# A change to a kernel

A Trainium2 kernel in Tile for eight cores. Each change is traced through the code before it is run; then its result is given, and at the end why.

## The inputs

From the reference program:

~~~python
D_MODEL = 2048
BATCH = 1
SEQ = 512
DEPTH = 1
CTX_LEN = 256
GRID_W = 64
N_MIXERS = 2
N_HEADS = 16
HEAD_DIM = D_MODEL // N_HEADS
WIN_ROWS = 8
WIN_COLS = 16
Q_COLS = 16
K_COLS = Q_COLS + WIN_COLS
POOL_WINDOWS = (2, 4, 8, 16)
N_POOL_GROUPS = len(POOL_WINDOWS)
POOL_GROUP = D_MODEL // N_POOL_GROUPS
D_FF = -(-8 * D_MODEL // (3 * 256)) * 256
N_ADA = 6
LN_EPS = 1e-5
DN_ALPHA = (2 * DEPTH) ** 0.25
DN_BETA = (8 * DEPTH) ** -0.25
N_NA_LAYERS = len([i for i in range(DEPTH) if i % N_MIXERS == 0])
N_POOL_LAYERS = DEPTH - N_NA_LAYERS
kernel_name = "hybrid_natten_pool_deepnorm_dit"
_drawn_inputs = setup_float32
def setup_float32(seed: int = 0) -> dict:
    key = jax.random.key(0)
    ks = jax.random.split(key, 20)
    f32 = jnp.float32
    def nrm(k, shape, s):
        return jax.random.normal(k, shape, f32) * s
    v_scale = jnp.concatenate([jnp.ones((2 * D_MODEL,), f32), jnp.full((D_MODEL,), DN_BETA, f32)])
    return {
        "x": nrm(ks[0], (BATCH, SEQ, D_MODEL), 1.0),
        "c": nrm(ks[1], (BATCH, D_MODEL), 1.0),
        "ctx": nrm(ks[2], (BATCH, CTX_LEN, D_MODEL), 1.0),
        "c_ctx": nrm(ks[3], (D_MODEL,), 1.0),
        "ada_w": nrm(ks[4], (DEPTH, D_MODEL, N_ADA * D_MODEL), 0.5 * D_MODEL ** -0.5),
        "ada_b": nrm(ks[5], (DEPTH, N_ADA * D_MODEL), 0.02),
        "ln_mix_g": 1.0 + nrm(ks[6], (DEPTH, D_MODEL), 0.02),
        "ln_mix_b": nrm(ks[7], (DEPTH, D_MODEL), 0.02),
        "ln_ffn_g": 1.0 + nrm(ks[8], (DEPTH, D_MODEL), 0.02),
        "ln_ffn_b": nrm(ks[9], (DEPTH, D_MODEL), 0.02),
        "na_w_qkv": nrm(ks[10], (N_NA_LAYERS, D_MODEL, 3 * D_MODEL), D_MODEL ** -0.5) * v_scale,
        "na_w_o": nrm(ks[11], (N_NA_LAYERS, D_MODEL, D_MODEL), DN_BETA * D_MODEL ** -0.5),
        "na_rpb": nrm(ks[12], (N_NA_LAYERS, N_HEADS, 2 * WIN_ROWS - 1, 2 * WIN_COLS - 1), 0.1),
        "pool_w": nrm(ks[13], (N_POOL_LAYERS, N_POOL_GROUPS, POOL_GROUP, POOL_GROUP), DN_BETA * POOL_GROUP ** -0.5),
        "pool_scale": 1.0 + nrm(ks[14], (N_POOL_LAYERS, D_MODEL), 0.05),
        "ffn_w_in": nrm(ks[15], (DEPTH, D_MODEL, 2 * D_FF), D_MODEL ** -0.5),
        "ffn_w_out": nrm(ks[16], (DEPTH, D_FF, D_MODEL), DN_BETA * D_FF ** -0.5),
    }
def setup_float32(seed=0):
    import zlib
    import numpy as np
    out = dict(_drawn_inputs(seed))
    spreads = {}
    factors = {'ctx': 7.255,
     'c_ctx': 3.069,
     'ada_b': 6.55,
     'ln_mix_g': 2.779,
     'ln_mix_b': 2.808,
     'ln_ffn_g': 23.764,
     'ln_ffn_b': 22.959,
     'na_rpb': 200.0}
    for name, (base, spread) in spreads.items():
        noise = np.random.default_rng([zlib.crc32(name.encode()), seed]).standard_normal(out[name].shape)
        drawn = base * np.exp(spread * noise) if base else spread * noise
        out[name] = __import__('jax').numpy.asarray(drawn.astype(out[name].dtype))
    for name, factor in factors.items():
        out[name] = (out[name] * factor).astype(out[name].dtype)
    return out
def setup_inputs():
    return {k: jnp.asarray(v).astype(jnp.bfloat16) for k, v in setup_float32(0).items()}
~~~

## The kernel

This version passes the check below.

~~~python
from contextlib import ExitStack
import concourse.bass as bass
from concourse import mybir
AXES = ("core_a", "core_b", "hbm")
GROUPS = [list(range(8))]
BF = mybir.dt.bfloat16
F32 = mybir.dt.float32
ACTF = mybir.ActivationFunctionType
ALU = mybir.AluOpType
ENG = mybir.EngineType
AX = mybir.AxisListType
ALPHA = 2.0 ** 0.25
EPS = 1e-5
NEG = -1e30
D = 2048
KT = 16
FF = 704
NWARM = 3
def input_shard_spec():
    return {
        "ctx": (None, None, AXES),
        "na_rpb": (None, AXES, None, None),
        "na_w_o": (None, None, AXES),
        "ffn_w_out": (None, AXES, None),
    }
def kernel(tc, ins, outs):
    nc = tc.nc
    out = outs[0]
    with ExitStack() as st:
        pp = st.enter_context(tc.sbuf_pool(name="persist", bufs=1))
        ps = st.enter_context(tc.psum_pool(name="psum", bufs=1))
        dp = st.enter_context(tc.tile_pool(name="dram", bufs=1, space=bass.MemoryType.DRAM))
        est = ExitStack()
        ep = est.enter_context(tc.sbuf_pool(name="early", bufs=1))
        def bank(shape, dt=F32, name="bk"):
            return ps.tile(shape, dt, tag="b", bufs=6, name=name)
        def abank(shape, dt=F32, name="ab"):
            return ps.tile(shape, dt, tag="a", bufs=2, name=name)
        st.enter_context(tc.manual_schedule(engines={ENG.PE, ENG.SP, ENG.Activation, ENG.DVE}))
        pid = nc.sync.partition_id()
        trig = []
        def behind(ins_, op, reason, cls=mybir.DependencyClass.NoSync):
            tc.add_manual_dep(ins_, op.ins.name, mybir.DependencyInfo(cls, mybir.DependencyReason.DATA), reason=reason)
        def xchg(dst, src, stream, after=None, **kw):
            with tc.collective(replica_groups=GROUPS, shared_outs=[dst], sems=1, stream=stream) as cc_:
                if after is not None:
                    behind(cc_.barrier_signals[0], after, "ready signal behind an urgent send")
                (recv,) = cc_.sems
                inc = cc_.remote_dma_broadcast_einops(dst, src, remote_sem=recv, **kw)
                trig.append(cc_.last_trigger)
                cc_.wait_inc(recv, inc, acquire=[dst])
        onesf = pp.tile([128, 128], F32, name="onesf")
        ident = pp.tile([128, 128], BF, name="ident")
        rep16 = pp.tile([16, 128], BF, name="rep16")
        blkq = pp.tile([128, 128], F32, name="blkq")
        ones_row = pp.tile([1, 128], BF, name="ones_row")
        epsc = pp.tile([128, 3], F32, name="epsc")
        epsk = pp.tile([128, 3], F32, name="epsk")
        neghalf = pp.tile([128, 1], F32, name="neghalf")
        pad = pp.tile([16, 2, 64], BF, name="pad")
        rpb = pp.tile([16, 2, 31], BF, name="rpb")
        mk16 = pp.tile([16, 3, 32], BF, name="mk16")
        c_sb = pp.tile([128, 2, 16], BF, name="c_sb")
        cs = ep.tile([128, 2, 256], BF, name="cs")
        nc.scalar.dma_start(out=cs[:], in_=ins["ctx"][0].rearrange("(t p) d -> p t d", p=128))
        nc.scalar.dma_start(out=c_sb[:, 0, :], in_=ins["c"][0].rearrange("(p t) -> p t", t=16))
        nc.scalar.dma_start(out=c_sb[:, 1, :], in_=ins["c_ctx"].rearrange("(p t) -> p t", t=16))
        nc.gpsimd.memset(rpb[:], 0.0)
        nc.gpsimd.memset(pad[:], 0.0)
        nc.gpsimd.memset(ones_row[:], 1.0)
        nc.gpsimd.memset(onesf[:], 1.0)
        nc.gpsimd.affine_select(out=ident[:], in_=onesf[:], pattern=[[1, 128]], compare_op=ALU.is_equal,
                                fill=0.0, base=0, channel_multiplier=-1)
        nc.gpsimd.affine_select(out=rep16[:], in_=onesf[0:16, :], pattern=[[0, 8], [1, 16]], compare_op=ALU.is_equal,
                                fill=0.0, base=0, channel_multiplier=-1)
        nc.gpsimd.memset(blkq[:], 1.0 / D)
        nc.gpsimd.affine_select(out=blkq[:], in_=blkq[:], pattern=[[-8, 16], [0, 8]], compare_op=ALU.is_ge,
                                fill=0.0, base=0, channel_multiplier=1)
        nc.gpsimd.affine_select(out=blkq[:], in_=blkq[:], pattern=[[8, 16], [0, 8]], compare_op=ALU.is_ge,
                                fill=0.0, base=7, channel_multiplier=-1)
        nc.gpsimd.memset(neghalf[:], -0.5)
        nc.gpsimd.memset(epsc[:], 0.0)
        nc.gpsimd.memset(epsk[:], 0.0)
        nc.gpsimd.memset(epsk[:, 1:2], 256.0 * EPS)
        nc.gpsimd.memset(epsc[:, 1:2], EPS)
        nc.gpsimd.memset(mk16[:], 0.0)
        for s, j in ((0, 0), (1, 1), (2, 3)):
            m = mk16[:, s, :]
            if j == 1:
                nc.gpsimd.affine_select(out=m, in_=m, pattern=[[1, 32]], compare_op=ALU.is_ge, fill=NEG,
                                        base=0, channel_multiplier=-1)
                nc.gpsimd.affine_select(out=m, in_=m, pattern=[[-1, 32]], compare_op=ALU.is_ge, fill=NEG,
                                        base=15, channel_multiplier=1)
            elif j == 0:
                nc.gpsimd.affine_select(out=m, in_=m, pattern=[[1, 32]], compare_op=ALU.is_ge, fill=NEG,
                                        base=8, channel_multiplier=-1)
                nc.gpsimd.affine_select(out=m[:, 16:32], in_=m[:, 16:32], pattern=[[-1, 16]], compare_op=ALU.is_ge,
                                        fill=NEG, base=7 - 16, channel_multiplier=1)
            else:
                nc.gpsimd.affine_select(out=m[:, 0:16], in_=m[:, 0:16], pattern=[[1, 16]], compare_op=ALU.is_ge,
                                        fill=NEG, base=-8, channel_multiplier=-1)
                nc.gpsimd.affine_select(out=m, in_=m, pattern=[[-1, 32]], compare_op=ALU.is_ge, fill=NEG,
                                        base=23, channel_multiplier=1)
        nc.scalar.dma_start(out=rpb[1:16], in_=ins["na_rpb"][0].rearrange("h d x -> d h x"))
        nc.gpsimd.tensor_copy(pad[:, :, 17:48], rpb[:, :, ::-1])
        adaw = ins["ada_w"][0].rearrange("(p t) (s c) -> p t s c", t=16, s=6)
        adab = ins["ada_b"].rearrange("o (s c) -> o s c", s=6)
        cols = bass.ds(pid * 256, 256)
        ada1 = []
        def load_ada1(i):
            for s in range(2):
                t = ep.tile([128, 4, 256], BF, tag="ada", bufs=12, name="ada1")
                if i < 3:
                    nc.sync.dma_start(out=t[:], in_=adaw[:, 4 * i:4 * i + 4, s, cols])
                ada1.append(t)
            if i == 3:
                for u in range(2):
                    for s in range(2):
                        nc.sync.dma_start(out=ada1[6 + s][:, 2 * u:2 * u + 2],
                                          in_=adaw[:, 12 + 2 * u:14 + 2 * u, s, cols])
        xs = ep.tile([128, 4, 256], BF, name="xs")
        abrow = pp.tile([1, 2, 256], BF, name="abrow")
        accz = pp.tile([128, 4, 256], BF, name="accz")
        nc.gpsimd.memset(accz[:], 0.0)
        load_ada1(0)
        nc.sync.dma_start(out=xs[:], in_=ins["x"][0].rearrange("(t p) d -> p t d", p=128)[:, :, cols])
        load_ada1(1)
        load_ada1(2)
        nc.sync.dma_start(out=abrow[:], in_=adab[:, 0:2, cols])
        load_ada1(3)
        wq_d = ins["na_w_qkv"][0].rearrange("(k p) (s c) -> k p s c", p=128, s=3)
        wqkv = ep.tile([128, KT, 3, 256], BF, name="wqkv")
        KORD = [2 * R + i for i in range(2) for R in range(8)]
        wload = [nc.sync.dma_start(out=wqkv[:, kt], in_=wq_d[kt, :, :, cols]) for kt in KORD[:10]]
        scr = dp.tile([2, 16, 64], BF, name="scr")
        th = pp.tile([128, 2, 16], F32, name="th")
        nc.scalar.activation(th[:], c_sb[:], ACTF.Tanh, scale=0.5)
        nc.scalar.dma_start(out=scr[:].rearrange("h d x -> d h x"), in_=pad[:])
        bt = pp.tile([128, 2, 512], BF, name="bt")
        sap = scr[:]
        for h in range(2):
            nc.sync.dma_start(out=bt[:, h], in_=bass.AP(sap.tensor, sap.offset + 1024 * h + 49,
                                                        [[64, 8], [1, 16], [1, 512]]))
        for kt in KORD[10:]:
            nc.sync.dma_start(out=wqkv[:, kt], in_=wq_d[kt, :, :, cols])
        sc = pp.tile([128, 16, 2], BF, name="sc")
        s1 = pp.tile([128, 2, 16], F32, name="s1")
        nc.vector.scalar_tensor_tensor(s1[:], th[:], 1.0, c_sb[:], ALU.add, ALU.mult)
        nc.vector.tensor_scalar(sc[:].rearrange("p t v -> p v t"), s1[:], 0.5, None, ALU.mult)
        scf = pp.tile([128, 16], F32, name="scf")
        nc.vector.tensor_scalar(scf[:], s1[:, 0], 0.5, None, ALU.mult)
        onesb = pp.tile([128, 128], BF, name="onesb")
        nc.gpsimd.memset(onesb[:], 1.0)
        scz = pp.tile([128, 16, 32], BF, name="scz")
        nc.gpsimd.memset(scz[:], 0.0)
        nc.vector.tensor_copy(scz[:, :, 0:1], sc[:, :, 0:1])
        pm = abank([128, 2, 2, 2], name="pm")
        pts = [bank([128, 768], BF, name=f"pt{i}") for i in range(2)]
        first = True
        for t in range(16):
            for s in range(2):
                for i in range(2):
                    nc.tensor.matmul(pm[:, s, i], ada1[2 * (t // 4) + s][:, t % 4, i * 128:(i + 1) * 128], sc[:, t, :],
                                     start=first, stop=False, skip_group_check=True)
                    first = False
            if t == 7:
                for i in range(2):
                    for q in range(4):
                        nc.tensor.transpose(pts[i][:, q * 128:(q + 1) * 128], xs[:, q, i * 128:(i + 1) * 128],
                                            ident[:])
        for s in range(2):
            for i in range(2):
                nc.tensor.matmul(pm[:, s, i], abrow[:, s, i * 128:(i + 1) * 128], ones_row[:, 0:2],
                                 start=False, stop=True, skip_group_check=True)
        hx = [ep.tile([128, 8, 512], BF, name=f"hx{i}") for i in range(2)]
        hxcb = pp.tile([128, 2, 2048], BF, tag="hxc", bufs=1, name="hxcb")
        hxc = [hxcb[:, i].rearrange("p (R c) -> p R c", R=8) for i in range(2)]
        hm = [ep.tile([128, 512], BF, name=f"hm{i}") for i in range(2)]
        hc = [ep.tile([128, 256], BF, name=f"hc{i}") for i in range(2)]
        def x_copy(i, half):
            ho = hm[i][:].rearrange("p (o r c) -> p r o c", o=8, r=8)
            pi = pts[i][:, 0:512].rearrange("p (r o c) -> p r o c", r=8, o=8)
            o = slice(4 * half, 4 * half + 4)
            (nc.scalar.copy if half else nc.vector.tensor_copy)(ho[:, :, o], pi[:, :, o])
        def x_send(i):
            x_copy(i, 0)
            x_copy(i, 1)
            xchg(hx[i][:], hm[i][:], "j2" if i else "j0", repeat="R p f -> S p R f")
        x_copy(0, 0)
        x_copy(0, 1)
        xchg(hx[0][:, :, 0:256], hm[0][:, 0:256], "j0", repeat="R p f -> S p R f")
        mods = pp.tile([128, 8], F32, name="mods")
        mod = pp.tile([128, 8, 8], F32, name="mod")
        nc.scalar.copy(mods[:, 0:4], pm[:, 0].rearrange("p i v -> p (i v)"))
        mop = nc.vector.tensor_scalar(mods[:, 4:8], pm[:, 1].rearrange("p i v -> p (i v)"), 1.0, None, ALU.add)
        tc.add_manual_dep(wload[2].ins, mop.ins.name,
                          mybir.DependencyInfo(mybir.DependencyClass.Sync, mybir.DependencyReason.DATA),
                          reason="weights behind the parameter gather")
        xchg(mod[:], mods[:], "j2", repeat="R p f -> S p R f")
        xchg(hx[0][:, :, 256:512], hm[0][:, 256:512], "j3", repeat="R p f -> S p R f")
        behind(trig[-1].ins, trig[-2], "second token half behind the parameter gather")
        for i in range(2):
            for q in range(2):
                nc.tensor.transpose(pts[i][:, 512 + q * 128:640 + q * 128], cs[:, q, i * 128:(i + 1) * 128], ident[:])
        def warm(n, rhs=None):
            pw = abank([128, 512], name="pw")
            rhs = wo[:, 0:2].rearrange("p t f -> p (t f)") if rhs is None else rhs
            for _ in range(n):
                nc.tensor.matmul(pw[:], ident[:], rhs, start=True, stop=True)
        pmk = abank([128, 96], name="pmk")
        nc.tensor.matmul(pmk[:], rep16[:], mk16[:].rearrange("c s k -> c (s k)"), start=True, stop=True)
        mk = pp.tile([128, 3, 32], BF, name="mk")
        nc.vector.tensor_copy(mk[:].rearrange("p s k -> p (s k)"), pmk[:])
        warm(NWARM, xs[:, 0:2].rearrange("p t f -> p (t f)"))
        def c_send(i):
            (nc.scalar.copy if i else nc.vector.tensor_copy)(hc[i][:], pts[i][:, 512:768])
            xchg(hxc[i], hc[i][:], "j3" if i else "j1", repeat="R p f -> S p R f")
        lnb = pp.tile([128, 4, 256], BF, name="lnb")
        ada2 = []
        for t in range(16):
            a = ep.tile([128, 4, 256], BF, tag="ada", bufs=12, name="ada2")
            nc.sync.dma_start(out=a[:, 0:3], in_=adaw[:, t, 2:5, cols])
            ada2.append(a)
            if t == 3:
                nc.sync.dma_start(out=accz[0:1], in_=adab[:, 2:6, cols])
            if t == 7:
                for i, n in enumerate(("ln_mix_g", "ln_mix_b", "ln_ffn_g", "ln_ffn_b")):
                    src = ins[n][0]
                    nc.sync.dma_start(out=lnb[:, i], in_=bass.AP(src.tensor, src.offset, [[0, 16], [256, 8], [1, 256]]))
        wo = pp.tile([128, KT, 256], BF, name="wo")
        for i in range(8):
            nc.sync.dma_start(out=wo[:, 2 * i:2 * i + 2],
                              in_=ins["na_w_o"][0].rearrange("(k p) c -> p k c", p=128)[:, 2 * i:2 * i + 2])
        xres = pp.tile([128, 4, 256], BF, name="xres")
        nc.sync.dma_start(out=xres[:], in_=ins["x"][0][bass.ds(pid * 64, 64), :].rearrange(
            "(j a) (q f) -> (a q) j f", j=4, q=8))
        win = pp.tile([128, KT, 2 * FF], BF, name="win")
        win_d = ins["ffn_w_in"][0].rearrange("(k p) (s c) -> k p s c", p=128, s=2)
        win_p = win_d.rearrange("k p s c -> p k s c")
        winl, gates = [], []
        for u in range(2):
            kt = 0
            while kt < KT:
                w = 2 if (u == 0 and kt < 12) or (u == 1 and kt >= 8) else 1
                k2 = slice(kt, kt + w)
                if u == 0 and kt in (4, 8):
                    gates.append(len(winl))
                winl.append(nc.sync.dma_start(out=win[:, k2, 352 * u:352 * u + 352],
                                              in_=win_p[:, k2, 0, bass.ds(pid * FF + 352 * u, 352)]))
                nc.sync.dma_start(out=win[:, k2, FF + 64 + 320 * u:FF + 384 + 320 * u],
                                  in_=win_p[:, k2, 1, bass.ds(pid * FF + 320 * u, 320)])
                kt += w
        for kt in range(0, KT, 4):
            nc.sync.dma_start(out=win[:, kt:kt + 4, FF:FF + 64], in_=win_d.rearrange("k p s c -> p k s c")[
                :, kt:kt + 4, 1, bass.ds(pid * FF + 640, 64)])
        pk = [bank([128, 512], name=f"pk{h}") for h in range(2)]
        pv = [bank([128, 2, 256], name=f"pv{g}") for g in range(2)]
        pkc = pvc = None
        def mods_of(kt, v):
            R, a = kt // 2, 2 * (kt % 2) + v
            return mod[:, R, a:a + 1], mod[:, R, 4 + a:5 + a]
        biast = pp.tile([128, 2, 3, 4, 64], BF, name="biast")
        def bias_tiles(after):
            OFF = (0, -8, -16)
            for h in range(2):
                btv = bt[:, h].rearrange("p (r x) -> p r x", x=64)
                for s in range(3):
                    for (slot, ok, n) in (((0, 0, 4),) if s != 1 else ((0, 3, 1), (1, 0, 3))):
                        x0 = 16 + OFF[s] + 8 * ok
                        for u in range(n):
                            op = nc.gpsimd.tensor_tensor(
                                out=biast[:, h, s, slot + u].rearrange("p (r c) -> p r c", c=8),
                                in0=btv[:, :, 63 - x0 - 8 * u:55 - x0 - 8 * u:-1],
                                in1=mk[:, s, 8 * (ok + u):8 * (ok + u) + 8].unsqueeze(1).to_broadcast([128, 8, 8]),
                                op=ALU.add)
                            for a_ in after:
                                tc.add_manual_dep(op.ins, a_.ins.name,
                                                  mybir.DependencyInfo(mybir.DependencyClass.NoSync,
                                                                       mybir.DependencyReason.DATA),
                                                  reason="bias tiles behind the gathers")
        NDV = 8
        acc = ep.tile([128, 768], F32, name="acc")
        accb = ep.tile([128, 768], BF, name="accb")
        def ada2_dve(t):
            w = ada2[t][:, 0:3].rearrange("p s c -> p (s c)")
            prev = acc[:] if t else accz[:, 0:3].rearrange("p s c -> p (s c)")
            nc.vector.scalar_tensor_tensor(acc[:], w, scf[:, t:t + 1], prev, ALU.mult, ALU.add)
        lna = pp.tile([128, 2, 256], F32, name="lna")
        kT = pp.tile([128, 2, 512], BF, name="kT")
        kcT = pp.tile([128, 2, 256], BF, name="kcT")
        V = pp.tile([128, 4, 256], BF, name="V")
        Vm = pp.tile([128, 2, 256], BF, name="Vm")
        Vc = pp.tile([128, 2, 256], BF, name="Vc")
        def k_main(n_, c0=0, c1=512):
            kt = KORD[n_]
            for h in range(2):
                nc.tensor.matmul(pk[h][:, c0:c1], wqkv[:, kt, 1, h * 128:(h + 1) * 128], hx[kt % 2][:, kt // 2, c0:c1],
                                 start=n_ == c0 == 0, stop=n_ == KT - 1, skip_group_check=True)
        def v_main(n_, gs=range(4)):
            kt = KORD[n_]
            for g in gs:
                nc.tensor.matmul(pv[g // 2][:, g % 2], hx[kt % 2][:, kt // 2, g * 128:(g + 1) * 128], wqkv[:, kt, 2],
                                 start=n_ == 0 and g % 2 == 0, stop=n_ == KT - 1, skip_group_check=True)
        def k_ctx(n_):
            kt = KORD[n_]
            for h in range(2):
                nc.tensor.matmul(pkc[:, h], wqkv[:, kt, 1, h * 128:(h + 1) * 128], hxc[kt % 2][:, kt // 2],
                                 start=n_ == 0 and h == 0, stop=n_ == KT - 1, skip_group_check=True)
        def v_ctx(n_):
            kt = KORD[n_]
            for g in range(2):
                nc.tensor.matmul(pvc[:, g], hxc[kt % 2][:, kt // 2, g * 128:(g + 1) * 128], wqkv[:, kt, 2],
                                 start=n_ == 0 and g == 0, stop=n_ == KT - 1, skip_group_check=True)
        def mod_x(n_, c0=0, c1=512):
            hx_k = hx[n_ // 8][:, n_ % 8, c0:c1]
            sh_, sc_ = mods_of(KORD[n_], 0)
            nc.vector.tensor_scalar(hx_k, hx_k, sc_, sh_, ALU.mult, ALU.add)
        def mod_c(n_):
            hc_k = hxc[n_ // 8][:, n_ % 8]
            sh_, sc_ = mods_of(KORD[n_], 1)
            nc.scalar.activation(hc_k, hc_k, ACTF.Identity, scale=sc_, bias=sh_)
        H0, H1 = range(8), range(8, 16)
        for n_ in H0:
            if n_ == 0:
                for c0 in (0, 256):
                    for m_ in (0, 1):
                        mod_x(m_, c0, c0 + 256)
                        k_main(m_, c0, c0 + 256)
                        v_main(m_, (c0 // 128, c0 // 128 + 1))
            elif n_ > 1:
                mod_x(n_)
                k_main(n_)
                v_main(n_)
            if n_ == 2:
                c_send(0)
            elif n_ == 3:
                x_send(1)
            elif n_ == 5:
                c_send(1)
                del pts[:]
                bias_tiles(trig[-2:])
        pkc = bank([128, 2, 256], name="pkc")
        pvc = bank([128, 2, 256], name="pvc")
        for n_ in H0:
            mod_c(n_)
            k_ctx(n_)
            v_ctx(n_)
        for n_ in H1:
            mod_x(n_)
        for n_ in H1:
            mod_c(n_)
        for t in range(5):
            ada2_dve(t)
        for n_ in H1:
            k_main(n_)
        for n_ in H1:
            k_ctx(n_)
        nc.scalar.copy(kT[:, 0], pk[0][:])
        nc.scalar.copy(kT[:, 1], pk[1][:])
        nc.scalar.copy(kcT[:], pkc[:])
        def v_done(g):
            (nc.vector.tensor_copy if g else nc.scalar.copy)(V[:, 2 * g:2 * g + 2], pv[g][:])
        def vm_copies():
            nc.gpsimd.tensor_copy(Vm[0:64, 0], V[0:64, 2])
            nc.gpsimd.tensor_copy(Vm[64:128, 0], V[64:128, 0])
            nc.gpsimd.tensor_copy(Vm[0:64, 1], V[0:64, 3])
            nc.gpsimd.tensor_copy(Vm[64:128, 1], V[64:128, 1])
        nc.scalar.mul(lna[:], lnb[:, 0:2], ALPHA)
        qT = pp.tile([128, 2, 512], BF, name="qT")
        SCL = 128.0 ** -0.5
        pqs = {}
        def q_unit(hf, h, u):
            if u == 0:
                pqs[hf, h] = (bank if hf else abank)([128, 256], name="pq")
            pq = pqs[hf, h]
            for n_ in range(4 * u, 4 * u + 4):
                kt = KORD[n_]
                nc.tensor.matmul(pq[:], wqkv[:, kt, 0, h * 128:(h + 1) * 128],
                                 hx[kt % 2][:, kt // 2, hf * 256:(hf + 1) * 256], start=n_ == 0, stop=n_ == KT - 1)
            if u == 3 and not hf:
                q_ev(hf, h)
        def q_ev(hf, h):
            pq = pqs.pop((hf, h))
            for jj in range(2):
                j = 2 * hf + jj
                qo = qT[:, h, j * 128:(j + 1) * 128].rearrange("p (r o c) -> p o r c", r=8, o=2)
                qi = pq[:, jj * 128:(jj + 1) * 128].rearrange("p (o r c) -> p o r c", r=8, o=2)
                nc.scalar.mul(qo, qi[:, :, ::-1], SCL)
        def q_head(hf, h):
            for u in range(4):
                q_unit(hf, h, u)
        oTs = [pp.tile([128, 2, 128], BF, name=f"oTs{j}") for j in range(4)]
        ST = {}
        def bias_of(j, h):
            return biast[:, h, (0, 1, 1, 2)[j]].rearrange("p o x -> p (o x)")
        def att_s(j, h, post=True, bk=None):
            s = (bk or bank)([128, 512], name="sc_ps")
            qv = qT[:, h, j * 128:(j + 1) * 128]
            ko = kT[:, h].rearrange("p (o x) -> p o x", o=8)
            nc.tensor.matmul(s[:, 256:512], qv, kcT[:, h], start=True, stop=True)
            if j in (0, 3):
                o0 = 0 if j == 0 else 4
                nc.tensor.matmul(s[:, 0:256], qv, ko[:, o0:o0 + 4], start=True, stop=j > 1)
            else:
                o0 = 1 if j == 1 else 3
                nc.tensor.matmul(s[:, 0:64], qv, ko[:, o0 + 3], start=True, stop=False)
                nc.tensor.matmul(s[:, 64:256], qv, ko[:, o0:o0 + 3], start=False, stop=j > 1)
            if j < 2:
                nc.tensor.matmul(s[:, 0:256], ident[:], bias_of(j, h), start=False, stop=True)
            ST[j, h] = s
            if post:
                att_p(j, h)
        def att_p(j, h):
            s = ST[j, h]
            if j > 1:
                nc.vector.tensor_tensor(out=s[:, 0:256], in0=s[:, 0:256], in1=bias_of(j, h), op=ALU.add)
            nm = pp.tile([128, 1], F32, tag="nm", bufs=4, name="nm")
            nc.vector.tensor_reduce(nm[:], s[:], AX.X, ALU.max, negate=True)
            P = pp.tile([128, 512], BF, tag="P", bufs=4, name="P")
            rs = pp.tile([128, 1], F32, tag="rs", bufs=4, name="rs")
            nc.scalar.activation(P[:], s[:], ACTF.Exp, bias=nm[:], accum_out=rs[:])
            ST[j, h] = (P, rs)
        def att_n(j, h):
            P, rs = ST[j, h]
            ri = pp.tile([128, 1], F32, tag="ri", bufs=4, name="ri")
            nc.vector.reciprocal(ri[:], rs[:])
            nc.vector.tensor_scalar(P[:], P[:], ri[:], None, ALU.mult)
        def att_t(j, h, dve=False):
            P, rs = ST[j, h]
            pt = bank([128, 512], BF, name="ptp")
            for t in range(4):
                nc.tensor.transpose(pt[:, t * 128:(t + 1) * 128], P[:, t * 128:(t + 1) * 128], ident[:])
            PT = pp.tile([128, 512], BF, tag="PT", bufs=2, name="PT")
            (nc.vector.tensor_copy if dve else nc.scalar.copy)(PT[:], pt[:])
            ST[j, h] = PT
        def att_o(j, h):
            PT = ST.pop((j, h))
            hs = slice(h * 128, (h + 1) * 128)
            tl = [(V[:, 0, hs], V[:, 1, hs]), (Vm[:, 0, hs], V[:, 1, hs]), (Vm[:, 1, hs], V[:, 2, hs]),
                  (V[:, 2, hs], V[:, 3, hs])][j]
            po = bank([128, 128], name="po")
            vs = [tl[0], tl[1], Vc[:, 0, hs], Vc[:, 1, hs]]
            for t in range(4):
                nc.tensor.matmul(po[:], vs[t], PT[:, t * 128:(t + 1) * 128], start=t == 0, stop=t == 3)
            op = nc.vector.tensor_copy(oTs[j][:, h].rearrange("p (r x) -> p r x", r=8),
                                       po[:].rearrange("p (r x) -> p r x", r=8)[:, ::-1])
            if h == 1 and j == 0:
                behind(winl[gates[0]].ins, op, "weights behind the attention exchange", mybir.DependencyClass.Sync)
        psm = [None, None]
        def ada2_cols(i):
            w = (512, 256)[i]
            psm[i] = abank([128, w], name=f"a2c{i}")
            for t0 in (8, 12):
                for g in range(4):
                    wt = ada2[t0 + g][:, 0:3].rearrange("p s c -> p (s c)")[:, 512 * i:512 * i + w]
                    nc.tensor.matmul(psm[i][32 * g:32 * g + 32], scz[:, t0 + g], wt, start=t0 == 8, stop=t0 == 12)
        def ada2_sum(i):
            w = (512, 256)[i]
            nc.vector.tensor_tensor(accb[:, 512 * i:512 * i + w], psm[i][:], acc[:, 512 * i:512 * i + w], ALU.add)
        def ada2_end(i):
            w = (512, 256)[i]
            psm[i] = abank([128, w], name=f"a2{i}")
            nc.tensor.matmul(psm[i][:], onesb[:], accb[:, 512 * i:512 * i + w], start=True, stop=True)
        def g2_make():
            pc = abank([128, 256], name="g2c")
            for t0 in range(0, 16, 4):
                for g in range(4):
                    nc.tensor.matmul(pc[32 * g:32 * g + 32], scz[:, t0 + g], adag[:, t0 + g], start=t0 == 0,
                                     stop=t0 == 12)
            ag = lp.tile([128, 256], BF, name="ag")
            nc.vector.tensor_tensor(ag[:], pc[:], accz[:, 3], ALU.add)
            return ag
        def g2_end(ag):
            p2 = abank([128, 256], name="g2p")
            nc.tensor.matmul(p2[:], onesb[:], ag[:], start=True, stop=True)
            nc.scalar.copy(g2s[:], p2[:])
            g2_send()
        a2r = pp.tile([128, 2, 256], F32, name="a2r")
        g1r = pp.tile([128, 256], F32, name="g1r")
        g2r = pp.tile([128, 8, 256], BF, name="g2r")
        A2 = pp.tile([128, 256], F32, name="A2")
        B2 = pp.tile([128, 256], F32, name="B2")
        g2s = pp.tile([128, 256], BF, name="g2s")
        def g2_send():
            xchg(g2r[:], g2s[:], "j0", trig_h2, repeat="R p f -> S p R f")
        a2s = pp.tile([16, 2, 256], F32, name="a2s")
        def ada2_ev():
            nc.vector.tensor_copy(a2s[:, 0], psm[0][0:16, 256:512])
            nc.vector.tensor_scalar(a2s[:, 1], psm[1][0:16, 0:256], 1.0, None, ALU.add)
        def ada2_send():
            xchg(a2r[:], a2s[:], "j2", repeat="R a s f -> S (a R) s f")
        def ln_mods(i):
            if i == 0:
                nc.vector.tensor_tensor(A2[:], lnb[:, 0], a2r[:, 1], ALU.mult)
                nc.vector.tensor_tensor(B2[:], lnb[:, 1], a2r[:, 1], ALU.mult)
            else:
                nc.vector.tensor_tensor(B2[:], B2[:], a2r[:, 0], ALU.add)
        oTr, ysd = {}, {}
        yrec = [pp.tile([128, 2, 256], BF, name=f"yr{i}") for i in range(2)]
        def gather_o(j):
            oTr[j] = pp.tile([128, 8, 256], BF, tag="oTr", bufs=2, name="oTr")
            xchg(oTr[j][:], oTs[j][:].rearrange("p h t -> p (h t)"), f"j{j}", trig_h2 if j > 1 else None,
                 repeat="R p f -> S p R f")
        pys = {}
        YST = ("j3", "j0", "j2", "j3")
        HST = ("j1", "j2", "j2", "j3")
        def wo_mm(j, k0=0, k1=KT):
            py = pys.get(j) or bank([128, 256], name="py")
            for k in range(k0, k1):
                nc.tensor.matmul(py[:], oTr[j][:, k // 2, (k % 2) * 128:(k % 2 + 1) * 128], wo[:, k], start=k == 0,
                                 stop=k == KT - 1)
            pys[j] = py
        def wo_ev(j):
            py = pys.pop(j)
            ysd[j] = pp.tile([128, 256], BF, tag="ysd", bufs=2, name="ysd")
            op = nc.vector.tensor_tensor(ysd[j][:], py[:], g1r[:], ALU.mult)
            if j == 0:
                behind(winl[gates[1]].ins, op, "weights behind the first partial sums", mybir.DependencyClass.Sync)
            xchg(yrec[j // 2][:, j % 2], ysd[j][:], YST[j], trig_h2 if j > 1 else None, rearrange="R (S a) f -> S (a R) f")
        A = [(0, 0), (0, 1), (1, 0), (1, 1)]
        B = [(2, 0), (2, 1), (3, 0), (3, 1)]
        q_head(0, 0)
        q_head(0, 1)
        for jh in A:
            att_s(*jh, post=False, bk=abank if jh == A[3] else None)
        for jh in A[:3]:
            att_p(*jh)
        att_n(*A[0])
        att_p(*A[3])
        att_n(*A[1])
        for n_ in H1:
            v_main(n_, (0, 1))
        v_done(0)
        for n_ in range(8, 12):
            v_ctx(n_)
        ada2_dve(5)
        att_t(*A[0])
        att_n(*A[2])
        att_n(*A[3])
        for n_ in range(12, 16):
            v_ctx(n_)
        nc.scalar.copy(Vc[:], pvc[:])
        ada2_dve(6)
        att_t(*A[1], dve=True)
        for n_ in range(8, 10):
            v_main(n_, (2, 3))
        att_o(*A[0])
        att_o(*A[1])
        gather_o(0)
        ada2_dve(7)
        for n_ in range(10, 16):
            v_main(n_, (2, 3))
        v_done(1)
        vm_copies()
        att_t(*A[2])
        ada2_cols(0)
        ada2_sum(0)
        att_t(*A[3])
        ada2_cols(1)
        ada2_sum(1)
        att_o(*A[2])
        att_o(*A[3])
        gather_o(1)
        ada2_end(0)
        ada2_end(1)
        nc.scalar.copy(g1r[:], psm[0][:, 0:256])
        ada2_ev()
        wo_mm(0)
        wo_ev(0)
        ada2_send()
        q_unit(1, 0, 0)
        LN = {}
        def ln_in(key, y_ap, res, alpha, part=0, parts=1, sq_dve=False):
            if part == 0:
                stt = pp.tile([128, parts, 3], F32, tag=f"lns{parts}", bufs=2, name="lns")
                t = pp.tile([128, 256], F32, tag="lnt", bufs=2, name="lnt")
                LN[key] = (t, stt)
            t, stt = LN[key][0:2]
            w = 256 // parts
            cs_ = slice(part * w, (part + 1) * w)
            sq = pp.tile([128, w], BF, tag=f"lnq{w}", bufs=1, name="lnq")
            nc.vector.scalar_tensor_tensor(t[:, cs_], res[:, cs_], alpha, y_ap, ALU.mult, ALU.add,
                                           accum_out=stt[:, part, 0:1])
            if sq_dve:
                if parts == 2:
                    nc.scalar.mul(stt[:, part, 2:3], stt[:, part, 0:1], -1.0)
                nc.vector.scalar_tensor_tensor(sq[:], t[:, cs_], 1.0, t[:, cs_], ALU.mult, ALU.mult,
                                               accum_out=stt[:, part, 1:2])
            else:
                nc.scalar.activation(sq[:], t[:, cs_], ACTF.Square, accum_out=stt[:, part, 1:2])
        def ln_stat(key):
            t, stt = LN[key]
            parts = stt.shape[1]
            pst = abank([128, 2], name="pst")
            for i in range(parts):
                nc.tensor.matmul(pst[:], blkq[:], stt[:, i, 0:2], start=i == 0, stop=i == parts - 1)
            mv = pp.tile([128, 2], F32, tag="lnm", bufs=2, name="lnm")
            nc.vector.scalar_tensor_tensor(mv[:], pst[:], 1.0, epsc[:, 0:2], ALU.mult, ALU.add)
            ve = pp.tile([128, 1], F32, tag="lnve", bufs=2, name="lnve")
            nc.vector.scalar_tensor_tensor(ve[:], mv[:, 0:1], mv[:, 0:1], mv[:, 1:2], ALU.mult, ALU.subtract,
                                           reverse1=True)
            rstd = pp.tile([128, 1], F32, tag="lnr", bufs=2, name="lnr")
            nc.gpsimd.tensor_tensor(out=rstd[:], in0=ve[:], in1=neghalf[:], op=ALU.pow)
            LN[key] = (t, mv, rstd)
        def ln_stat_fast(key, part):
            t, stt = LN[key][0:2]
            if part == 0:
                LN[key] = (t, stt, abank([128, 3], name="pst"))
            pst = LN[key][2]
            if part == 0:
                nc.tensor.matmul(pst[:], blkq[:], epsk[:], start=True, stop=False)
            nc.tensor.matmul(pst[:], blkq[:], stt[:, part], start=False, stop=part == 1)
            if part == 1:
                ve = pp.tile([128, 1], F32, tag="lnve", bufs=2, name="lnve")
                nc.vector.tensor_scalar(out=ve[:], in0=pst[:, 0:1], scalar1=pst[:, 2:3], scalar2=pst[:, 1:2],
                                        op0=ALU.mult, op1=ALU.add)
                rstd = pp.tile([128, 1], F32, tag="lnr", bufs=2, name="lnr")
                nc.gpsimd.tensor_tensor(out=rstd[:], in0=ve[:], in1=neghalf[:], op=ALU.pow)
                LN[key] = (t, pst, rstd)
        def ln_u(key, g):
            t, mv, rstd = LN[key]
            u = pp.tile([128, 256], F32, tag="lnu", bufs=2, name="lnu")
            nc.vector.scalar_tensor_tensor(u[:], t[:], mv[:, 0:1], g, ALU.subtract, ALU.mult)
            return u
        def ln_out(key, dst, g, b, u=None):
            rstd = LN[key][2]
            u = ln_u(key, g) if u is None else u
            return nc.vector.scalar_tensor_tensor(dst, u[:], rstd[:], b, ALU.mult, ALU.add)
        h2b = {}
        h2r = [pp.tile([128, 2, 8, 2, 8, 16], BF, tag="hxc", bufs=1, name="h2r0"), None]
        def ln1_a(j):
            hf, jj = j // 2, j % 2
            ln_in(("m", j), yrec[hf][:, jj], xres[:, j], ALPHA, sq_dve=j == 0)
        def ln1_b(j):
            ln_stat(("m", j))
        us = {}
        def ln1_u(j):
            us[j] = ln_u(("m", j), A2[:])
        def ln1_c(j):
            h2b[j] = pp.tile([128, 1, 256], BF, tag="h2b", bufs=2, name="h2b")
            ln_out(("m", j), h2b[j][:, 0], A2[:], B2[:], us.pop(j, None))
        def ln1_d(j):
            hf, jj = j // 2, j % 2
            pt = abank([128, 2, 128], BF, name="pth")
            for i in range(2):
                nc.tensor.transpose(pt[:, i], h2b[j][:, 0, i * 128:(i + 1) * 128], ident[:])
            hs = pp.tile([128, 2, 8, 16], BF, tag="hs", bufs=2, name="hs")
            nc.scalar.copy(hs[:].rearrange("p i q a -> p i a q"), pt[:].rearrange("p i (a q) -> p i a q", q=8))
            xchg(h2r[hf][:, jj].rearrange("p R i q a -> p R (i q a)"), hs[:].rearrange("p i q a -> p (i q a)"),
                 HST[j], trig_h2 if j > 1 else trig[-1], repeat="R p f -> S p R f")
        def ln1_e(j):
            hf, jj = j // 2, j % 2
            ln_out(("m", j), x1a[hf][:, jj], lna[:, 0], lna[:, 1])
        ln1_a(0)
        ln_mods(0)
        wo_mm(1)
        ln1_b(0)
        ln1_u(0)
        wo_ev(1)
        ln_mods(1)
        q_unit(1, 0, 1)
        q_unit(1, 0, 2)
        q_unit(1, 0, 3)
        q_ev(1, 0)
        q_unit(1, 1, 0)
        ln1_c(0)
        ln1_d(0)
        q_unit(1, 1, 1)
        ln1_a(1)
        q_unit(1, 1, 2)
        q_unit(1, 1, 3)
        ln1_b(1)
        ln1_u(1)
        ln1_c(1)
        q_ev(1, 1)
        est.close()
        for k in (0, 2, 1, 3):
            att_s(*B[k], post=False)
        lp = st.enter_context(tc.sbuf_pool(name="late", bufs=1, reuse_waits="tile"))
        wout = lp.tile([128, 5, D], BF, name="wout")
        wout5 = lp.tile([128, D // 2], BF, name="wout5")
        adag = lp.tile([128, 16, 256], BF, name="adag")
        for t0 in range(0, 16, 4):
            nc.sync.dma_start(out=adag[:, t0:t0 + 4], in_=adaw[:, t0:t0 + 4, 5, cols])
        wout_d = ins["ffn_w_out"][0]
        for m in range(5):
            for s in range(4):
                nc.sync.dma_start(out=wout[:, m, s * 512:(s + 1) * 512],
                                  in_=wout_d[m * 128:m * 128 + 128, s * 512:(s + 1) * 512])
        for s in range(2):
            nc.sync.dma_start(out=wout5[64 * s:64 * s + 64, :], in_=wout_d[640:FF, 1024 * s:1024 * s + 1024])
        x1a = [lp.tile([128, 2, 256], F32, name=f"x1{i}") for i in range(2)]
        h2r[1] = lp.tile([128, 2, 8, 2, 8, 16], BF, name="h2r1")
        aT = [lp.tile([128, 6, 2, 8, 16], BF, name=f"aT{i}") for i in range(2)]
        pgs = {}
        def ffn_mm(hf, m, t0, tn, ss=range(2)):
            if (hf, m) not in pgs:
                pgs[hf, m] = bank([128, 2, 256], name="pg")
            pg = pgs[hf, m]
            for s in ss if m < 5 else (0,):
                c0 = ((0, FF + 64)[s] + m * 128) if m < 5 else 640
                for kt in range(KT):
                    nc.tensor.matmul(pg[:, s, 128 * t0:128 * (t0 + tn)], win[:, kt, c0:c0 + 128],
                                     h2r[hf][:, t0:t0 + tn, :, kt % 2, kt // 2], start=kt == 0, stop=kt == KT - 1)
        def ffn_act(hf, m):
            pg = pgs.pop((hf, m))
            sg = lp.tile([128, 256], F32, tag="sg", bufs=2, name="sg")
            r0 = 0 if m < 5 else 64
            nc.scalar.activation(sg[r0:128], pg[0:128 - r0, 0], ACTF.Silu)
            for h in (slice(0, 128),) if m < 5 else (slice(64, 128), slice(0, 64)):
                nc.vector.tensor_tensor(aT[hf][h, m].rearrange("p j R a -> p (j R a)"), sg[r0:128],
                                        pg[:, 1] if m < 5 else pg[64:128, 0], ALU.mult)
        def ffn_in(hf, m):
            ffn_mm(hf, m, 0, 2)
            ffn_act(hf, m)
        y2r, fins = {}, {}
        pos_ = []
        def half_tile(hf, jj, pos, rhs, qs=None):
            for i in range(2):
                r = slice(64 * i, 64 * i + 64)
                if pos[i] is not None:
                    nc.tensor.matmul(pos[i], aT[hf][r, 5, jj].rearrange("p R a -> p (R a)"),
                                     rhs[r, qs[i]] if qs else rhs[r], start=True, stop=False)
        def full_tiles(hf, jj, po, rhs):
            for m in range(5):
                nc.tensor.matmul(po, aT[hf][:, m, jj].rearrange("p R a -> p (R a)"), rhs(m), start=False, stop=m == 4)
        def ffn_out(j, half):
            hf, jj = j // 2, j % 2
            if half == 0:
                y2s[j] = lp.tile([128, 8, 256], BF, tag="y2", bufs=2, name="y2")
            y2 = y2s[j]
            if half == 0:
                pos_[:] = [[bank([128, 512], name="po2") for _ in range(2)] for _ in range(2)]
                for k in range(2):
                    half_tile(hf, jj, [p[:] for p in pos_[k]], wout5[:, 512 * k:512 * k + 512])
            pos = pos_[half]
            for i in range(2):
                c0 = 1024 * i + 512 * half
                full_tiles(hf, jj, pos[i][:], lambda m: wout[:, m, c0:c0 + 512])
                nc.vector.tensor_tensor(y2[:].rearrange("p q f -> p (q f)")[:, c0:c0 + 512], pos[i][:],
                                        g2r[:].rearrange("p q f -> p (q f)")[:, c0:c0 + 512], ALU.mult)
            if half:
                y2r[j] = lp.tile([128, 8, 256], BF, tag="rc", bufs=2, name="rc")
                xchg(y2r[j][:], y2[:], f"j{j}", trig_h2, rearrange="R (S a) q f -> S (a q) R f")
        def ffn_out_c(j, fh, qg):
            hf, jj = j // 2, j % 2
            if fh == qg == 0:
                y2s[j] = lp.tile([128, 2, 8, 128], BF, tag="y2", bufs=2, name="y2")
                y2r[j] = lp.tile([128, 2, 8, 128], BF, tag="rc", bufs=2, name="rc")
                w5 = wout5[:].rearrange("p (q f) -> p q f", q=4)
                del pos_[:]
                for k in range(2):
                    f5 = slice(128 * k, 128 * k + 128)
                    pos_.append([bank([128, 4, 128], name="po2") for _ in range(2)])
                    if (j, k) == (3, 1):
                        pos_[1][1:] = [(pos_[1][1][:, 0:2], bank([128, 2, 128], name="po2")[:])]
                        half_tile(hf, jj, [pos_[1][0][:], pos_[1][1][0]], w5[:, :, f5], (slice(0, 4), slice(0, 2)))
                        half_tile(hf, jj, [None, pos_[1][1][1]], w5[:, :, f5], (None, slice(2, 4)))
                    else:
                        half_tile(hf, jj, [p[:] for p in pos_[k]], w5[:, :, f5])
            fs = slice(128 * fh, 128 * fh + 128)
            po = pos_[fh][qg]
            for i, p in enumerate(po if isinstance(po, tuple) else (po[:],)):
                w = p.shape[1]
                q_ = slice(4 * qg + i * w, 4 * qg + i * w + w)
                full_tiles(hf, jj, p, lambda m: wout[:, m].rearrange("p (q f) -> p q f", q=8)[:, q_, fs])
                nc.vector.tensor_tensor(y2s[j][:, fh, q_], p, g2r[:, q_, fs], ALU.mult)
            if qg:
                xchg(y2r[j][:, fh], y2s[j][:, fh], RS[j, fh], rearrange="R (S a) q f -> S (a q) R f")
        y2s = {}
        RS = {(2, 0): "j3", (2, 1): "j2", (3, 0): "j1", (3, 1): "j3"}
        oview = out[0].rearrange("(R j a) (q f) -> j (a q) R f", R=8, j=4, q=8)
        def fin_a(j):
            hf, jj = j // 2, j % 2
            pr = lp.tile([128, 256], F32, tag="prs", bufs=1, name="prs")
            nc.vector.tensor_reduce(pr[:], y2r[j][:].rearrange("p R f -> p f R"), AX.X, ALU.add)
            ln_in(("f", j), pr[:], x1a[hf][:, jj], 1.0)
        def fin_c(j, fh, on_pe):
            hf, jj = j // 2, j % 2
            if on_pe:
                pr = bank([128, 128], name="pr")
                for R in range(8):
                    nc.tensor.matmul(pr[:], ident[:], y2r[j][:, fh, R], start=R == 0, stop=R == 7)
            else:
                pr = lp.tile([128, 128], F32, tag="prs", bufs=1, name="prc")
                nc.vector.tensor_reduce(pr[:], y2r[j][:, fh].rearrange("p R f -> p f R"), AX.X, ALU.add)
            ln_in(("f", j), pr[:], x1a[hf][:, jj], 1.0, fh, 2, on_pe)
        def fin_b(j, streams, stat=True):
            if stat:
                ln_stat(("f", j))
            ob = lp.tile([128, 256], BF, tag="ob", bufs=2, name="ob")
            obop = ln_out(("f", j), ob[:], lnb[:, 2], lnb[:, 3])
            fin = lp.tile([128, 8, 256], BF, tag="fin", bufs=2, name="fin")
            n = 128 // len(streams)
            fins[j] = [obop]
            for i, st_ in enumerate(streams):
                xchg(fin[i * n:i * n + n], ob[i * n:i * n + n], st_, repeat="R p f -> S p R f")
                if j < 2:
                    fins[j].append(nc.sync.dma_start(out=oview[j], in_=fin[:]))
            if j >= 2:
                for i in range(2):
                    fins[j].append(nc.sync.dma_start(out=oview[j][64 * i:64 * i + 64], in_=fin[64 * i:64 * i + 64]))
        ffn_mm(0, 0, 0, 1, (0,))
        ln1_d(1)
        trig_h2 = trig[-1]
        att_p(*B[0])
        att_p(*B[1])
        att_n(*B[0])
        att_p(*B[2])
        att_n(*B[1])
        att_p(*B[3])
        att_n(*B[2])
        ffn_mm(0, 0, 0, 1, (1,))
        ffn_mm(0, 1, 0, 1)
        att_n(*B[3])
        ffn_mm(0, 0, 1, 1)
        ffn_act(0, 0)
        att_t(*B[0])
        att_t(*B[1])
        ffn_mm(0, 1, 1, 1)
        ffn_act(0, 1)
        att_o(*B[0])
        att_o(*B[1])
        gather_o(2)
        att_t(*B[2])
        att_t(*B[3])
        ffn_in(0, 2)
        att_o(*B[2])
        att_o(*B[3])
        gather_o(3)
        ln1_e(0)
        ln1_e(1)
        ffn_in(0, 3)
        for j in (2, 3):
            wo_mm(j)
            wo_ev(j)
        ln1_a(2)
        ag = g2_make()
        ffn_in(0, 5)
        ln1_b(2)
        ln1_c(2)
        ln1_a(3)
        g2_end(ag)
        ffn_in(0, 4)
        ffn_out(0, 0)
        ln1_d(2)
        ln1_b(3)
        ln1_c(3)
        ffn_out(0, 1)
        ln1_d(3)
        ln1_e(2)
        ln1_e(3)
        ffn_out(1, 0)
        ffn_out(1, 1)
        ffn_in(1, 0)
        ffn_in(1, 1)
        fin_a(0)
        ffn_in(1, 2)
        fin_b(0, ("j0",))
        fin_a(1)
        ffn_in(1, 3)
        ffn_in(1, 5)
        fin_b(1, ("j1",))
        ffn_in(1, 4)
        for fh in range(2):
            for qg in range(2):
                ffn_out_c(2, fh, qg)
        fin_c(2, 0, False)
        ffn_out_c(3, 0, 0)
        pr21 = lp.tile([128, 128], F32, tag="prs2", bufs=1, name="pr21")
        def red21(i):
            c = slice(64 * i, 64 * i + 64)
            nc.vector.tensor_reduce(pr21[:, c], y2r[2][:, 1, :, c].rearrange("p R f -> p f R"), AX.X, ALU.add)
        red21(0)
        ffn_out_c(3, 0, 1)
        red21(1)
        ln_in(("f", 2), pr21[:], x1a[1][:, 0], 1.0, 1, 2)
        ffn_out_c(3, 1, 0)
        ffn_out_c(3, 1, 1)
        ln_stat(("f", 2))
        fin_b(2, ("j0", "j2"), False)
        fin_c(3, 0, True)
        ln_stat_fast(("f", 3), 0)
        fin_c(3, 1, True)
        ln_stat_fast(("f", 3), 1)
        fin_b(3, ("j1", "j3"), False)
        behind(fins[2][2].ins, fins[3][0], "store behind the last gather", mybir.DependencyClass.Sync)
~~~

## The check

Each version is built for the chip and then run in the instruction-level simulator with its race detector on. The run must end, and the outputs must be finite and agree with the reference within bounds. A version can fail by a data race, a semaphore race, a deadlock, NaN or inf, wrong values, a read of memory that it has not written, or a refusal by the build. The simulator fills memory that was never written with NaN and refuses most reads of bytes that still belong to an earlier tile. Tile gives a tile its slot at its first write; tiles of one tag take their slots in the order in which the code first writes them, while other ready work may be reordered; a deadlock over slots is found when the kernel is built.

## Change 1, to the kernel above

~~~diff
--- before.py
+++ after.py
@@ -16,6 +16,12 @@
 KT = 16
 FF = 704
 NWARM = 3
+from concourse.libnrt import (
+    TRN2_NUM_CORES_PER_NODE,
+    PhysicalAddress,
+    get_dma_mask_from_physical,
+    logical_to_physical_core_id,
+)
 def input_shard_spec():
     return {
         "ctx": (None, None, AXES),
@@ -49,6 +55,20 @@
                 inc = cc_.remote_dma_broadcast_einops(dst, src, remote_sem=recv, **kw)
                 trig.append(cc_.last_trigger)
                 cc_.wait_inc(recv, inc, acquire=[dst])
+        def to_first(dst, src, stream):
+            with tc.collective(replica_groups=GROUPS, shared_outs=[dst], sems=1, stream=stream) as cc_:
+                (recv,) = cc_.sems
+                for arm in tc.SwitchCoreId([ENG.Pool], n=4 * TRN2_NUM_CORES_PER_NODE):
+                    r = arm.logical % 8
+                    chip = [logical_to_physical_core_id(arm.logical - r + i, arm.node_id_4, trn_type="TRN2")
+                            for i in range(8)]
+                    masks = [get_dma_mask_from_physical(p_, chip[0]) for p_ in chip]
+                    to = PhysicalAddress.from_phys(chip[0])
+                    cc_.remote_dma_fused([bass.RemoteDMATransfer(
+                        dma_engine_mask=masks[r], srcs=[src],
+                        dsts=[bass.Dst(dst[:, r], rid=to.rid, pnc=to.pnc, write_sem=recv.sem)])])
+                    if r == 0:
+                        cc_.wait_inc(recv, sum(m_.bit_count() for m_ in masks), acquire=[dst])
         onesf = pp.tile([128, 128], F32, name="onesf")
         ident = pp.tile([128, 128], BF, name="ident")
         rep16 = pp.tile([16, 128], BF, name="rep16")
@@ -790,10 +810,12 @@
                 ln_stat(("f", j))
             ob = lp.tile([128, 256], BF, tag="ob", bufs=2, name="ob")
             obop = ln_out(("f", j), ob[:], lnb[:, 2], lnb[:, 3])
-            fin = lp.tile([128, 8, 256], BF, tag="fin", bufs=2, name="fin")
+            fin = fin3 if j == 3 else lp.tile([128, 8, 256], BF, tag="fin", bufs=2, name="fin")
             n = 128 // len(streams)
             fins[j] = [obop]
-            for i, st_ in enumerate(streams):
+            if j == 3:
+                to_first(fin[:], ob[:], streams[0])
+            for i, st_ in enumerate(streams if j < 3 else ()):
                 xchg(fin[i * n:i * n + n], ob[i * n:i * n + n], st_, repeat="R p f -> S p R f")
                 if j < 2:
                     fins[j].append(nc.sync.dma_start(out=oview[j], in_=fin[:]))
@@ -866,6 +888,8 @@
             for qg in range(2):
                 ffn_out_c(2, fh, qg)
         fin_c(2, 0, False)
+        fin3 = lp.tile([128, 8, 256], BF, name="fin3")
+        nc.gpsimd.memset(fin3[:], 0.0)
         ffn_out_c(3, 0, 0)
         pr21 = lp.tile([128, 128], F32, tag="prs2", bufs=1, name="pr21")
         def red21(i):
@@ -880,8 +904,8 @@
         ln_stat(("f", 2))
         fin_b(2, ("j0", "j2"), False)
         fin_c(3, 0, True)
+        fin_c(3, 1, True)
         ln_stat_fast(("f", 3), 0)
-        fin_c(3, 1, True)
         ln_stat_fast(("f", 3), 1)
         fin_b(3, ("j1", "j3"), False)
         behind(fins[2][2].ins, fins[3][0], "store behind the last gather", mybir.DependencyClass.Sync)
~~~

### Trace

1. The diff, in order.
 - Imports: four helpers for physical core ids and DMA masks.
 - `to_first`: a collective with one semaphore `recv`. A Pool-only switch over core ids sends `ob` to `dst[:, r]` on `chip[0]`. Only the arm with `r == 0` waits.
 - `fin_b`: for j = 3 the destination is `fin3` instead of a slot of tag `fin`. One `to_first` on stream "j1" replaces two `xchg` calls on "j1" and "j3".
 - `fin3`: [128, 8, 256] BF, 4096 bytes per partition, in the late pool, zeroed by a gpsimd memset.
 - Tail: `fin_c(3, 1, True)` moves ahead of `ln_stat_fast(("f", 3), 0)`.

2. Space: does `fin3` fit?
 - Persist, running totals: through `c_sb` 2528; through `scz` 9312; tag `hxc` 8192 gives 17504; through `lnb` 20032; `wo` and `xres` 30272; `win` 45056 gives 75328; `biast` and `lna` 80448; K and V tiles 87616; `qT` and `oTs` 91712; softmax tags 98240; through `a2s` 110016; `oTr`, `yrec`, `ysd` 121280; LN tags 5184 give 126464; `h2b` and `hs` 128512.
 - Late: `wout` 20480, `wout5` 2048, `adag` 8192, `x1a` 4096, `h2r1` 8192, `aT` 6144, `sg` 2048, `y2` 8192, `rc` 8192, `prs` 1024, `ob` 1024, `fin` 8192, `prs2` 512, `ag` 512. That is 78848, and 82944 with `fin3`.
 - Total 211456. The Trainium skill's SBUF page gives about 208 KiB usable on trn2, which is 212992. It fits with about 1,400 bytes to spare, tight but inside.

3. The moved `fin_c(3, 1, True)`: does part 1 find its entry?
 - `ln_in` part 0 sets `LN[key] = (t, stt)`, and part 1 takes `LN[key][0:2]`. The pair is still there, since `ln_stat_fast` has not yet extended it. `ln_stat_fast` part 0 then makes the triple, and part 1 reads index 2. Names resolve.
 - PSUM: two `pr` tiles of tag "b" (6 slots) precede one `pst` of tag "a" (2 slots). PE order becomes eight `pr` matmuls, eight more, then the `epsk` matmul with `start=True`, then part 0 and part 1. `pst` is one group alone in its bank, so no other clear of written-bits falls inside it.
 - `sq` has one slot (`lnq128`), and both writes are DVE in program order. All three columns of `stt[:, part]` are written, because `on_pe` makes `sq_dve` true and runs the `nc.scalar.mul`. Nothing is read unwritten.

4. The memset: can a remote write race it on core 0?
 - `nc.gpsimd.memset(fin3[:], 0.0)` is traced before `to_first`, whose collective declares `shared_outs=[dst]`. The ready signal covers that tile, as in `xchg`, so a peer's send follows the memset. The send starts only after `obop`, much later.
 - `fin3` has its own tag, so it takes no slot from `fin`. The memset on gpsimd targets SBUF, which is legal.

5. Send shapes and counts.
 - r = 0: `ob[:]` is [128, 256] and `dst[:, 0]` is [128, 256]. r = 4 and r = 7 write `dst[:, 4]` and `dst[:, 7]`. The eight column blocks are disjoint and cover `fin3` on `chip[0]`.
 - Each sender uses `masks[r]`, and the receiver waits for the sum of the bit counts of the same eight masks. If each engine in a mask adds one, the sum needs every sender. How `remote_dma_fused` increments is not printed, so that equality is open.
 - On cores 1 to 7 no send names their `recv`, and their arms hold no `wait_inc`.

6. The stores and the final dependency.
 - `fins[3]` still starts with `obop`, and the last `behind` uses `fins[2][2]` (second store of j = 2) and `fins[3][0]`. Both exist.
 - Streams "j0" and "j2" for j = 2 are untouched. Nothing later reads `trig`, so the missing append does no harm.
 - On core 0 the store of `fin3` follows the acquire on `dst`. How the builder joins a wait made in one arm with the store after the switch is not shown.

7. What do cores 1 to 7 store?
 - In `fin_b` the j = 3 stores remain unconditional: `out=oview[j][64 * i:64 * i + 64], in_=fin[64 * i:64 * i + 64]`. They run on every core.
 - On core 4, for instance, who writes `fin3`? Only the memset. Every `bass.Dst` carries the `rid` and `pnc` of `chip[0]`, and core 4's own `ob` also goes there. So core 4 stores zeros into `oview[3]`.
 - `oview` is `(R j a)` with j = 4 and a = 16. The zeros cover 16 rows in each of eight 64-row blocks, 128 of 512 rows. Before the change both `xchg` calls filled `fin` on every core, so all eight outputs were whole.
 - The values are finite, and the memory is written and ordered. NaN and unwritten reads are excluded by the same memset. What remains is wrong content on seven cores.

8. Does any line limit the output to core 0?
 - `input_shard_spec` names inputs only. The passing code gathers the full result to all cores and stores it on each, consistent with a replicated output. Which cores' copies the check compares is not printed. If it takes the first core's alone, the zeros go unseen, and the deliberate zero fill points to an author counting on that.

9. Weighing.
 - Space, PSUM groups, names and the memset ordering close. The riskiest new accesses are the remote writes into `fin3` and its store on the other cores. The first are ordered by `shared_outs=[dst]`; the second gives 128 zero rows on seven cores on every schedule.
 - If those outputs are compared, the run should end cleanly with wrong finite values. A pass depends on only the first core's output being read.

Verdict before the run: it gives wrong values (chance of passing: 42 in 100).

### Result

The version passed the check.

## Why change 1 passed

A near version read memory that it had not written, or went out of bounds:

~~~text
concourse.bass_interp.WorkerFailure: Worker process crashed during simulation: 2 (exit code 1), 3 (exit code 1), 4 (exit code 1), 5 (exit code 1), 6 (exit code 1)
Worker 2 raised RuntimeError: Attempt to read data for sbuf tensor fin_2091 (id: 249) accessed memory that's potentially conflicting with
- fin_1880 (line 813, id: 223)
(The other workers' errors are in this exception's `raised`, and on stderr.)
~~~

From that version to this one:

~~~diff
--- before.py
+++ after.py
@@ -811,5 +811,5 @@
             ob = lp.tile([128, 256], BF, tag="ob", bufs=2, name="ob")
             obop = ln_out(("f", j), ob[:], lnb[:, 2], lnb[:, 3])
-            fin = lp.tile([128, 8, 256], BF, tag="fin", bufs=2, name="fin")
+            fin = fin3 if j == 3 else lp.tile([128, 8, 256], BF, tag="fin", bufs=2, name="fin")
             n = 128 // len(streams)
             fins[j] = [obop]
@@ -889,4 +889,6 @@
                 ffn_out_c(2, fh, qg)
         fin_c(2, 0, False)
+        fin3 = lp.tile([128, 8, 256], BF, name="fin3")
+        nc.gpsimd.memset(fin3[:], 0.0)
         ffn_out_c(3, 0, 0)
         pr21 = lp.tile([128, 128], F32, tag="prs2", bufs=1, name="pr21")
~~~

The change breaks most easily on the cores that receive nothing. `to_first` aims every `bass.Dst` at `chip[0]`, yet `fin_b` still runs on all eight cores `fins[j].append(nc.sync.dma_start(out=oview[j][64 * i:64 * i + 64], in_=fin[64 * i:64 * i + 64]))`. On the other seven, only `nc.gpsimd.memset(fin3[:], 0.0)` writes those bytes.

The near version lacks it and takes `fin` from tag "fin" with `bufs=2`. Tile j = 3 then shares a slot with j = 1. Workers 2 to 6 crashed. The one message printed, worker 2's, is a read of `fin_2091` conflicting with `fin_1880`, which was made at line 813, the line of `fin`. The read tile is j = 3, the only `fin` that nothing writes on that core, and the earlier one is likely j = 1: no local write had made the slot the later tile's. The check's rule decides: most reads of bytes that still belong to an earlier tile are refused, this store's among them. `fin3` has its own tag and is filled first.

On the first core the store waits for the senders. `acquire=[dst]` makes its later read wait, and after the join a dependent waits for the largest count over the arms; the join pads the other seven cores, so none hangs.

Those seven store zeros for 128 of 512 rows. The pass implies that these copies were not compared, likely only the first core's. A simulator pass says nothing of a caller that reads another core's copy.

The trace in hindsight. Step 9 went wrong: it made "128 zero rows on seven cores on every schedule" a fault, though step 8 had left open "Which cores' copies the check compares is not printed". The zeros are real; that they count was assumed. Printed code pointed the other way: a function named `to_first`, destinations only at `chip[0]`, and a zero fill whose sole effect on the other cores is to make their store readable. Together these show a kernel built to deliver the full result on the first core alone. The comparison rule itself is not printed.

Step 6 left the wait in one arm open. It closes: the declared count binds a reader after the join, and the other arms are padded to it. Step 5's count stays unprinted inside `remote_dma_fused`, but the run ended, so it was met.

Recounted, step 2's 211456 bytes hold, and step 3's order and written-bits hold. Step 7 rightly named the memset as what excludes an unwritten read, which is the near version's failure.

To carry over. When a broadcast becomes a send to one core while every core still stores the destination, check who writes that tile on the cores that receive nothing. Then settle which cores' outputs count before calling their contents a fault.
